# A change to a kernel

A Trainium2 kernel in raw Bass. Each change is traced through the code before it is run; then its result is given, and at the end why.

## The inputs

From the reference program:

~~~python
D_MODEL = 1024
BATCH = 1
SEQ = 256
DEPTH = 2
GRID_W = 64
CTX_LEN = 256
HEAD_DIM = 64
ATTN_HEADS = 8
KV_HEADS = 2
Q_PER_KV = ATTN_HEADS // KV_HEADS
ATTN_WIDTH = ATTN_HEADS * HEAD_DIM
KV_WIDTH = KV_HEADS * HEAD_DIM
WINDOW = 128
BLOCK = 128
FOURIER_GROUPS = 4
FOURIER_GROUP_DIM = 64
FOURIER_WIDTH = FOURIER_GROUPS * FOURIER_GROUP_DIM
CONV_GROUPS = 4
CONV_WIDTH = 256
CONV_TAPS = 3
MIX_WIDTH = ATTN_WIDTH + FOURIER_WIDTH + CONV_WIDTH
PROJ_SIZES = (ATTN_WIDTH, KV_WIDTH, KV_WIDTH, ATTN_WIDTH,
              FOURIER_WIDTH, FOURIER_WIDTH,
              CONV_WIDTH, CONV_WIDTH, CONV_WIDTH, CONV_WIDTH)
PROJ_WIDTH = 2 * ATTN_WIDTH + 2 * KV_WIDTH + 2 * FOURIER_WIDTH + 4 * CONV_WIDTH
ROPE_FREQS = HEAD_DIM // 4
ROPE_BASE = 10000.0
NORM_EPS = 1e-6
N_EVEN = (DEPTH + 1) // 2
N_ODD = DEPTH // 2
N_MOD = 9
D_FF = 2816
EPS = 1e-6
DA_HEADS = 4
DA_HD = 64
DA_VD = 2 * DA_HD
ML_HEADS = 4
ML_QK = 64
ML_V = 128
ML_CONV = 3
GLA_HEADS = 4
GLA_K = 128
CHUNK = 64
def setup_inputs(seed=0):
    out = dict(first_inputs(seed))
    for name, value in second_inputs(seed + 1).items():
        if name != "x":
            out[name + "_2"] = value
    return out
def setup_inputs(seed=0):
    import zlib
    import numpy as np
    out = dict(_drawn_inputs(seed))
    spreads = {}
    factors = {'b_mod': 3.092,
     'sink': 21.561,
     'conv_b': 8.0,
     'mlstm_conv_b_2': 3.831,
     'mlstm_norm_g_2': 3.322}
    for name, (base, spread) in spreads.items():
        noise = np.random.default_rng([zlib.crc32(name.encode()), seed]).standard_normal(out[name].shape)
        drawn = base * np.exp(spread * noise) if base else spread * noise
        out[name] = jnp.asarray(drawn.astype(out[name].dtype))
    for name, factor in factors.items():
        out[name] = (out[name] * factor).astype(out[name].dtype)
    return out
~~~

## The kernel

This version passes the check below. Parts that the changes do not touch are left out, as marked.

~~~python
import math
from contextlib import ExitStack
import numpy as np
import concourse.bass as bass
from concourse import mybir
F32 = mybir.dt.float32
U32 = mybir.dt.uint32
F32R = mybir.dt.float32r
ALU = mybir.AluOpType
ACT = mybir.ActivationFunctionType
AX = mybir.AxisListType
P = 128
D = 1024
KC = D // P
SEQ = 256
CTX = 256
NT = SEQ + CTX
TT = NT // P
# ... lines 19 to 31 left out
GLA_HEADS = 4
CHUNK = 64
LAM_INIT = 0.8 - 0.6 * math.exp(-0.3 * 0)
GLA_TAU = 16.0
STAGE = 2
RING = 4
DEEP = 4
LEAD = 3
# ... lines 40 to 96 left out
        self.kind, self.rises, self.kw, self.start = kind, rises, kw, {}
    def at(self, name, k=0):
        return self.start.get(name, 0) + k
# ... lines 100 to 114 left out
def plan():
    ph = []
    def add(kind, rises, **kw):
        ph.append(Phase(kind, rises, **kw))
# ... lines 119 to 125 left out
    def gemm(w, col0, n, evac, tok=(0, NT), src="h", ks=(KC,), row0=0, fed=True, peel=False, sumsq=None, hper=0, order=tuple(range(KC)), rises=None, **kw):
        per = 2 if evac == "tok" else len(ks)
        r = gemm_rises(n, per, evac, fed, sumsq, (tok[1] - tok[0]) // SEQ)
        for name, count in (rises or {}).items():
            r[name] = r.get(name, 0) + count
        host = None
        if hper:
            host, hosted = take(hper * (n // 4))
            r.update(hosted)
        add("gemm", r, hper=hper, host=host, order=order, w=w, col0=col0, n=n, evac=evac, tok=tok, src=src, ks=ks,
            per=per, step=2 if evac == "tok" else 4, row0=row0, fed=fed, peel=peel or not fed or sumsq == "resid", sumsq=sumsq, **kw)
# ... lines 137 to 159 left out
    for l in range(DEPTH):
        both = l < DEPTH - 1
# ... lines 162 to 175 left out
        else:
            gemm(("w_in", l), 0, 4, "copy", tok=(0, nt), dst=0, extra="post_c",
                 rises={"rstd_ready": 1, "added": 4, "presq": 3, "pre_added": 2})
            gemm(("w_in", l), 768, 4, "copy", tok=(0, nt), dst=6, extra="sum_c", rises={"presq": 1, "ms_sum": 1, "rms_ready": 1, "diag_ready": 1})
            gemm(("w_in", l), 1280, 4, "copy", tok=(0, nt), dst=10, extra="pre_c", norm=(1, 0), first=0, done=(0, 0, 0),
                 rises={"rstd_ready": 1, "t_ready": 8, "hi_ready": 6, "h_ready": 4})
            add("gates", {"gates_done": 1}, nt=nt)
            gemm(("w_in", l), 1792, 4, "copy", tok=(0, nt), dst=14, extra="pre_c", norm=(1, 0), first=4, done=(8, 6, 4),
                 rises={"hi_ready": 2, "h_ready": 4})
# ... lines 185 to 194 left out
        if both:
            gemm(("w_out", l), 0, 4, "post", tok=(0, nt), dst=0, l=l, sumsq="y", hper=4, order=OUT_ORDER, clear=True, adds=4,
                 rises={"sq_used": 4, "sums_clear": 1})
# ... lines 198 to 200 left out
        else:
            gemm(("w_out", l), 0, 4, "post", tok=(0, nt), dst=0, l=l, sumsq="y", hper=2, order=OUT_ORDER, clear=True, adds=4, extra="sum_ctx2", norm=(2, 0), first=-3, done=(0, 0, 0),
                 rises={"sq_used": 4, "sums_clear": 1, "ms_sum": 1, "rms_ready": 1, "diag_ready": 1, "rstd_ready": 1, "presq": 4, "pre_added": 2, "t_ready": 2})
# ... lines 204 to 206 left out
    for l in range(DEPTH):
        last = l == DEPTH - 1
        if l:
            modvec(1, l, (0, 1, 2))
        def ffn(i, nt, hpers):
            w = ("ffn_w_in_2", l, i)
            if (l, i) == (0, 0):
                add("head", {"unit_done": 4, "w_hi": 4, "w_ready": 4, "c_done": 2, **{f"bank_free{b}": 1 for b in range(4)}, "ms_sum": 2, "rms_ready": 2,
# ... lines 215 to 218 left out
            for half in range(2):
                if (l, i, half) == (0, 0, 0):
                    gemm(w, 2 * P, 2 * FH - 4, "swiglu", tok=(0, nt), dst=2, hper=hpers[0])
                    modvec(1, 0, (0,), (1,))
                else:
                    gemm(w, half * FH * P, 2 * FH, "swiglu", tok=(0, nt), dst=0, hper=hpers[2 * half])
                gemm(("ffn_w_out_2", l, i), 0, KC, "resid", tok=(0, nt), src="g", ks=(6, 5), row0=half * FH, l=l, g=2 * i,
                     sumsq="resid" if half else None, fed=not (last and i and half), peel=i and half, hper=hpers[2 * half + 1])
# ... lines 227 to 233 left out
        if l == 0:
            gemm(w, 0, 8, "copy", dst=0, hper=2)
            add("rotary", {"roped2": 1, "lam_e": 1}, half=0)
            gemm(w, 1024, 2, "tok", dst="vda")
            add("rotary", {"roped2": 1}, half=1)
            gemm(w, 1536, 4, "copy", dst=8, hper=2)
            add("presplit", {"small_hi": 1, "small_lo": 1, "lam_ready": 1}, l=l)
            gemm(w, 2048, 2, "tok", dst="vm")
            add("rows", {"gate_rows": 1, "gate_bias": 1, "gate_ln": 1, "rows_ready": 1})
            gemm(w, 2560, 4, "copy", dst=12, fed=False, hper=2)
# ... lines 244 to 248 left out
            gemm(("even_w_out_2", 0), 0, 8, "resid", l=l, g=1, sumsq="resid")
        else:
            add("presplit", {"small_hi": 1, "small_lo": 1}, l=l)
            gemm(w, 0, 4, "copy", tok=(0, SEQ), dst=0)
            add("decay_gates", {"lr_done": 1, "lr_sb": 1, "z_done": 8, "z_sb": 8})
# ... lines 254 to 263 stand in the diff
    norm("final", SEQ)
    add("store", {"out_T": 4, "out_sb": 4})
    total = {}
    for p in ph:
        p.start = dict(total)
        for k, v in p.rises.items():
            total[k] = total.get(k, 0) + v
    return ph, total
def build_program(nc, t, const, out):
    phases, total = plan()
    seen = {}
    with ExitStack() as stack:
        def sb(name, shape, dt=F32):
            return stack.enter_context(nc.sbuf_tensor(name, shape, dt))
        sizes = {"resid": KC * NT, "big": 24 * NT, "hT": KC * NT, "mixT": KC * NT, "vtok": TT * D + TT * ML_HEADS, "stage": STAGE * KC * P,
                 "scr": 2 * RING * KC * P, "modw": 2 * KC * SEG,
# ... lines 280 to 286 left out
        def over(name, base, at, shape, dt=F32):
            return nc.alloc_sbuf_tensor_at(name, shape, dt, offset=base_of[base] + 4 * at)
        resid = over("resid", "resid", 0, [P, KC, NT])
        big = over("big", "big", 0, [P, 24 * NT])
        big3 = big[:, :].rearrange("p (c n) -> p c n", n=NT)
        vtok = over("vtok", "vtok", 0, [P, TT, D])
        vda = over("vda", "vtok", 0, [P, TT, 4, P])
        vm = over("vm", "vtok", TT * 4 * P, [P, TT, 4, P + 1])
        hT = over("hT", "hT", 0, [P, KC, NT])
        mixT = over("mixT", "mixT", 0, [P, KC, NT])
        stage = over("stage", "stage", 0, [P, STAGE, KC, P])
        scr = over("scr", "scr", 0, [P, 2 * RING * KC * P])
        modw = over("modw", "modw", 0, [P, 2, KC, SEG])
        deep = over("deep", "modw", 0, [P, DEEP, KC, P])
        wgate_p = [over(f"wgate_{n}", "big", (20 + 2 * i) * NT, [P, KC, P], F32R) for i, n in enumerate(("hi", "lo"))]
        wlr_p = [over(f"wlr_{n}", at, 0, [P, KC, 64], F32R) for n, at in (("hi", "wfbd"), ("lo", "svec"))]
        h_hi = over("h_hi", "hT", 0, [P, KC, NT], F32R)
        h_lo = over("h_lo", "mixT", 0, [P, KC, NT], F32R)
        g_hi = over("g_hi", "big", 0, [P, 12, NT], F32R)
        g_lo = over("g_lo", "big", 12 * NT, [P, 12, NT], F32R)
        w_hi = over("w_hi", "scr", 0, [P, RING, KC, P], F32R)
        w_lo = over("w_lo", "scr", 4096, [P, RING, KC, P], F32R)
# ... lines 309 to 318 left out
        ps = stack.enter_context(nc.psum_tensor("ps", [P, 8, BANK], F32))
        epsc = sb("epsc", [P, 1])
# ... lines 321 to 335 left out
        small = sb("small", [P, 256])
# ... lines 337 to 341 left out
        def S(name):
            if name not in sems:
                sems[name] = stack.enter_context(nc.semaphore(name))
            return sems[name]
        def up(ins, name, times=1, by=1):
            seen[name] = seen.get(name, 0) + times * by
            return ins.then_inc(S(name), by)
# ... lines 349 to 358 left out
        ident = C("ident")
# ... lines 360 to 383 left out
        def turns(eng, n, step, peel=False):
# ... lines 385 to 418 left out
        def sp_setup(eng, p):
            vectors(eng, rows1, ROWS1)
            eng.dma_start(ident, const[:, 0:P]).then_inc(S("rows_in"), 16)
# ... lines 422 to 453 left out
        def sp_segment(eng, p, i, per_turn, x):
# ... lines 455 to 464 left out
            eng.dma_start(modb[0:2, par, :], b[l:l + 1, cols].broadcast_to([2, SEG])).then_inc(mod_full[par], 16)
# ... lines 466 to 475 left out
        def sp_four(eng, p, w, cols, segments=False):
# ... lines 477 to 492 left out
        def sp_gemm(eng, p):
            k = p.kw
            w, ks, u0, per, step = weight(k["w"]), k["ks"], p.at("unit_done"), k["per"], k["step"]
# ... lines 496 to 498 left out
            for i, js, _ in turns(eng, k["n"], step):
                for j in js:
                    for s in range(per):
                        u = u0 + j * per + s
                        slot, full, _, again = arrival(u)
                        if u >= STAGE:
                            eng.wait_ge(S("w_ready"), i * (step * per) + (u - again + 1))
# ... lines 506 to 518 left out
        def sp_store(eng, p):
            for tile in range(2):
                for half in range(2):
                    eng.wait_ge(S("out_sb"), 2 * tile + half + 1)
                    eng.dma_start(out[tile * P:(tile + 1) * P, half * 512:half * 512 + 512],
                                  vtok[:, tile, half * 512:half * 512 + 512]).then_inc(S("out_written"), 16)
            eng.wait_ge(S("out_written"), 64)
        mm, tr = nc.tensor.matmul, nc.tensor.transpose
# ... lines 527 to 590 left out
        def pe_post_sums(eng, p, v, used, ready, k):
            eng.wait_ge(S("sq_used"), used)
            pe_half_sums(v, [sqsum[:, v * SEQ:(v + 1) * SEQ]], True, False)
            eng.wait_ge(S("sq_ready"), ready)
# ... lines 595 to 672 left out
        def pe_gemm(eng, p):
            k = p.kw
            a, b = k["tok"]
            ks, u0, per, step, evac = k["ks"], p.at("unit_done"), k["per"], k["step"], k["evac"]
# ... lines 677 to 679 left out
            def weights(i, u):
                eng.wait_ge(S("w_ready"), i * (step * per) + (u + 1))
# ... lines 682 to 812 left out
        def act_cross(eng, p):
            l, u0, used = p.kw["l"], p.at("unit_done"), p.at("sq_used")
            def keep(half, k):
                cols = slice(half * SEQ, (half + 1) * SEQ)
                eng.wait_ge(S("unit_done"), u0 + k + 1) if half else eng.wait_ge(S("x_done"), p.at("x_done", k + 1))
# ... lines 818 to 847 left out
        def act_head(eng, p):
# ... lines 849 to 858 left out
            def gate(half, q):
                cols, bank = slice(half * SEQ, (half + 1) * SEQ), 2 * q + 1 - half
                eng.wait_ge(S("c_done"), p.at("c_done", q + 1)) if half else eng.wait_ge(S("unit_done"), u0 + 2 * q + 2)
# ... lines 862 to 884 left out
        def act_split(eng, u, i=0, turn=0, rounds=1):
            slot, full, arrived, _ = arrival(u, i, turn)
            eng.wait_ge(full, arrived)
            if u >= RING:
                eng.wait_ge(S("unit_done"), i * turn + (u - RING + 1))
            up(act(w_hi[:, u % RING], slot, ACT.Copy), "w_hi", rounds)
        def act_feed(eng, p, units=range(LEAD)):
            for s in units:
                act_split(eng, p.at("unit_done") + s)
        def act_high(p, c, x, nt, **kw):
            up(act(h_hi[:, c, 0:nt], x, ACT.Copy, **kw), "hi_ready")
        def act_presplit(eng, p):
# ... lines 897 to 899 left out
            eng.wait_ge(S("unit_done"), p.at("unit_done"))
            if p.kw["l"] == 0:
                eng.wait_ge(S("roped2"), p.at("roped2"))
                eng.wait_ge(S("lam_e"), p.at("lam_e"))
                up(act(small[:, 162:164], small[:, 160:162], ACT.Exp), "lam_ready")
            up(act(parts[0][:, :, :], w[:, :, :], ACT.Copy), "small_hi")
        def act_gemm(eng, p):
            k = p.kw
            a, b = k["tok"]
            n = b - a
            u0, per, step, evac = p.at("unit_done"), k["per"], k["step"], k["evac"]
            turn = per * step
            if p.at("decayed"):
                eng.wait_ge(S("decayed"), p.at("decayed"))
            for i, js, rounds in turns(eng, k["n"], step, peel=k["peel"]):
                for j in js:
                    for x in splits(p, i, j, rounds):
                        if rounds > 1:
# ... lines 918 to 925 stand in the diff
                        act(small[:, 212:213], epsc[:, :], ACT.Sqrt)
                    if evac == "swiglu" and j % 2 == 0:
                        eng.wait_ge(S("unit_done"), i * turn + (u0 + j + 1))
                        eng.wait_ge(S(f"bank_free{j + 1}"), p.at(f"bank_free{j + 1}") + i)
                        up(act(sg[:, j // 2, 0:n], ps[:, j, 0:n], ACT.Silu), f"bank_free{j}", rounds)
                    elif evac == "tok":
                        eng.wait_ge(S("unit_done"), i * turn + (u0 + 2 * j + 2))
                        up(act(tok_dst(k, i, j, 0), tok_out(j, 0), ACT.Copy), f"bank_free{2 * j}", rounds)
                    elif evac == "copy" and j % 2 and not k["sumsq"]:
                        eng.wait_ge(S("unit_done"), i * turn + (u0 + j + 1))
                        up(act(gemm_dst(k, i, j, n), ps[:, j, 0:n], ACT.Copy), f"bank_free{j}", rounds)
                    if evac == "post":
                        eng.wait_ge(S("unit_done"), u0 + j + 1)
                        act_square(eng, p, ps[:, j, 0:n], i, j, rounds)
                        for v in range(n // SEQ):
                            last = act_post_half(eng, p, k["l"], j, k["dst"] + j, v)
                        up(last, f"bank_free{j}")
                    elif k["sumsq"] and i * step + j == k["n"] - 1:
                        act(small[:, 212:213], epsc[:, :], ACT.Sqrt)
# ... lines 945 to 951 left out
                    elif k["sumsq"]:
# ... lines 953 to 959 left out
        def tok_dst(k, i, j, half):
            tiles = slice(2 * half, 2 * half + 2)
            if k["dst"] == "vtok":
                return vtok[:, tiles, bass.ds(i * (2 * SEQ) + (k["dst0"] + j) * SEQ, SEQ)].rearrange("p a (g n) -> p a g n", n=P)
            return {"vda": vda, "vm": vm}[k["dst"]][:, tiles, 2 * j:2 * j + 2, 0:P]
        def gemm_dst(k, i, j, n):
            return big[:, bass.ds(i * (4 * NT) + (k["dst"] + j) * NT, n)]
        def act_store(eng, p):
            for g in (1, 3):
                eng.wait_ge(S("out_T"), g + 1)
                eng.wait_ge(S("out_sb"), g)
                up(act(vtok[:, g // 2, (g % 2) * 512:(g % 2) * 512 + 512], ps[:, g, :], ACT.Copy), "out_sb")
        V = nc.vector
        def link(ins):
            chain["dve"] += 1
            ins.then_inc(S("dve_chain"), 1)
            nc.vector.wait_ge(S("dve_chain"), chain["dve"])
        def dve_setup(eng, p):
            for z in (svec[:, :, :, :], wfbd[:, :, :], modb[:, :, :], wgate[:, :, :], gateb[:, :], wlr[:, :, :]):
                V.memset(z, 0.0).then_inc(S("zeroed"), 1)
            V.memset(epsc[:, :], EPS).then_inc(S("eps_set"), 1)
# ... lines 981 to 1086 left out
        def dve_pre_half(eng, p, v, m, n, after_first=None):
# ... lines 1088 to 1115 left out
        def dve_head(eng, p):
# ... lines 1117 to 1128 left out
            def gated(half, q):
                cols, bank, n = slice(half * SEQ, (half + 1) * SEQ), 2 * q + 1 - half, 2 * (1 - half) + q + 1
                eng.wait_ge(S("sg_half"), p.at("sg_half", n))
                if half == 0:
                    eng.wait_ge(S("unit_done"), u0 + 2 * q + 2)
# ... lines 1134 to 1172 left out
        def dve_split(eng, u, i=0, turn=0, rounds=1):
            eng.wait_ge(S("w_hi"), i * turn + (u + 1))
            up(V.tensor_tensor(w_lo[:, u % RING], arrival(u)[0], w_hi[:, u % RING].bitcast(F32), ALU.subtract), "w_ready", rounds)
        def dve_feed(eng, p, units=range(LEAD)):
            for s in units:
                dve_split(eng, p.at("unit_done") + s)
# ... lines 1179 to 1185 left out
        def dve_gemm(eng, p):
            k = p.kw
            a, b = k["tok"]
            n = b - a
            u0, per, step, evac = p.at("unit_done"), k["per"], k["step"], k["evac"]
            turn = per * step
            def evacuate(i, j, rounds):
                if evac == "post" or evac in ("copy", "swiglu") and (j % 2) != (evac == "swiglu"):
                    return
                eng.wait_ge(S("unit_done"), i * turn + (u0 + j * per + per))
                if evac == "swiglu":
# ... lines 1197 to 1199 left out
                    cols = bass.ds(i * (2 * NT) + (k["dst"] + j // 2) * NT, n)
# ... lines 1201 to 1205 left out
                elif evac == "resid":
                    gate = modA[2 + k["l"]][:, :, :, :].rearrange("p s c v -> p (s c v)")
                    for v in range(n // SEQ):
# ... lines 1209 to 1213 left out
                        if k["sumsq"] and i * step + j == k["n"] - 1 and (v + 1) * SEQ < n:
                            up(last, "half_evac")
                    up(last, f"bank_free{j}", rounds)
                elif evac == "tok":
# ... lines 1218 to 1220 left out
            for i, js, rounds in turns(eng, k["n"], step, peel=k["peel"]):
                for j in js:
# ... lines 1223 to 1225 left out
                    for x in splits(p, i, j, rounds):
                        if rounds > 1:
                            dve_split(eng, u0 + x, i, turn, rounds)
                        else:
                            dve_split(eng, u0 + i * turn + x)
# ... lines 1231 to 1236 stand in the diff
                        dve_extra(eng, p, j)
        def pool_sums(eng, p, n, items, step):
            if p.at("ms_sum"):
                eng.wait_ge(S("ms_sum"), p.at("ms_sum"))
            up(nc.gpsimd.memset(sqsum[:, :], 0.0), "sums_clear")
            eng.wait_ge(S("sums_clear"), p.at("sums_clear", 1))
            for i, js, rounds in turns(eng, items - 1, step):
                for j in js:
                    eng.wait_ge(S("sq_ready"), i * step + (p.at("sq_ready") + j + 1))
                    if p.at("sq_used") + j:
                        eng.wait_ge(S("sq_used"), i * step + (p.at("sq_used") + j))
# ... lines 1248 to 1251 left out
        def pool_add_square(eng, p, cols, slot, ready, used):
            eng.wait_ge(S("sq_ready"), ready)
# ... lines 1254 to 1262 left out
        def pool_cross(eng, p):
            ready, used = p.at("sq_ready"), p.at("sq_used")
            for k in range(3):
                pool_add_square(eng, p, slice(0, SEQ), k % 2, ready + k + 1, used + k)
            pool_add_square(eng, p, slice(SEQ, NT), 0, ready + 5, used + 3)
            pool_pairs(eng, p)
            for k in (1, 2):
                pool_add_square(eng, p, slice(SEQ, NT), k % 2, ready + 5 + k, used + 3 + k)
        def pool_head(eng, p):
            pool_pairs(eng, p)
        def pool_gemm(eng, p):
            k = p.kw
            if k["evac"] == "post":
                n = k["tok"][1] - k["tok"][0]
                if k.get("extra") == "sum_ctx2":
                    pool_pairs(eng, p)
                if k["clear"]:
                    eng.wait_ge(S("unit_done"), p.at("unit_done", 1))
# ... lines 1281 to 1287 left out
            elif p.kw["sumsq"]:
                eng.wait_ge(S("unit_done"), p.at("unit_done", 1))
# ... lines 1290 to 1301 left out
        def conv3(x, y, taps, w, bias, sets, done=None):
# ... lines 1303 to 1307 left out
            ins = G.tensor_tensor(y[:, :, 0:SEQ - 1], y[:, :, 0:SEQ - 1], tap2[:, :, 1:SEQ], ALU.add)
# ... lines 1309 to 1405 left out
        def act_mix1(eng, p):
# ... lines 1407 to 1423 left out
            def exps(n):
# ... lines 1425 to 1428 left out
                up(act(probs[:, n % 4, 0:kt * P], ps[:, n % 4, 0:kt * P], ACT.Exp, bias=nm[:, n:n + 1], scale=HD ** -0.5,
                       accum_out=rsum[:, n:n + 1]), "probs_raw")
# ... lines 1431 to 1552 left out
        ssq = small[:, 168:200]
# ... lines 1554 to 1680 left out
        def act_even(eng, p):
            evacuated(eng, p)
            def exps(i):
# ... lines 1684 to 1687 left out
                for c in range(2):
                    n = 2 * i + c
                    b = 2 * (i % 3) + c
                    up(act(probs2[:, b, 0:kt * P], ps[:, b, 0:kt * P], ACT.Exp, bias=nm[:, n:n + 1], scale=HD ** -0.5,
                           accum_out=rsum[:, n:n + 1]), "probs_raw")
# ... lines 1693 to 1722 left out
            def square_mem(h):
                eng.wait_ge(S("mem_done"), p.at("mem_done", 2 * h + 2))
                for tile in range(TT):
# ... lines 1726 to 1728 left out
                    act(junk, mtok[:, tile, h, :], ACT.Square, accum_out=ssq[:, 16 + 4 * tile + h:17 + 4 * tile + h]).then_inc(S("act_chain"), 1)
# ... lines 1730 to 1792 left out
        def dve_even(eng, p):
# ... lines 1794 to 1863 left out
            for j in range(8):
# ... lines 1865 to 1869 left out
                if j == 2:
                    dve_feed(eng, p, (0, 1))
                if j == 5:
                    dve_feed(eng, p, (2,))
            eng.wait_ge(S("roots"), p.at("roots", 1))
            up(V.reciprocal(ssq[:, 0:16], ssq[:, 0:16]), "rstds")
            memory(7)
            eng.wait_ge(S("roots"), p.at("roots", 2))
            up(V.reciprocal(ssq[:, 16:32], ssq[:, 16:32]), "rstds")
            eng.wait_ge(S("rstds"), p.at("rstds", 2))
            rs = ssq[:, 16:32].rearrange("p (t h) -> p t h", h=4)
            for h in range(ML_HEADS):
                m = mtok[:, :, h, :]
                up(V.tensor_tensor(m, m, rs[:, :, h].unsqueeze(2).broadcast_to([P, TT, P]), ALU.mult), "mem_normed")
            for h in range(DA_HEADS):
                eng.wait_ge(S("hi_ready"), p.at("hi_ready", h + 1))
                up(V.scalar_tensor_tensor(h_lo[:, h, :], ps[:, h, :], small[:, 165:166], h_hi[:, h, :].bitcast(F32), ALU.mult, ALU.subtract), "h_ready")
            eng.wait_ge(S("osig"), p.at("osig", 1))
            for h in range(ML_HEADS):
                eng.wait_ge(S("mem_T"), p.at("mem_T", h + 1))
                up(V.scalar_tensor_tensor(mixT[:, 4 + h, :], ps[:, 4 + h, :], cols2[:, ML_G + h:ML_G + h + 1], big3[:, 12 + h, :], ALU.mult, ALU.mult),
# ... lines 1891 to 1894 left out
        def pool_even(eng, p):
            evacuated(eng, p)
            up(G.memset(vm[:, :, :, P:P + 1], 1.0), "ones_set")
            for c in range(4):
                w = [cols2[:, MCONV_W + tap * 4 + c:MCONV_W + tap * 4 + c + 1] for tap in range(3)]
                conv3(big3[:, 8 + c, :], big3[:, 16 + c, :], (convt[:, 0, :], convt[:, 1, :]), w, cols2[:, MCONV_B + c:MCONV_B + c + 1], 2,
                      "conv_lin" if c == 3 else None)
            eng.wait_ge(S("rstds"), p.at("rstds", 1))
# ... lines 1903 to 1914 stand in the diff
        bend, blast, eblast = small[:, 0:8], small[:, 32:64], small[:, 64:96]
        STREAMS = [(d, h) for d in range(2) for h in range(GLA_HEADS)]
        def pe_decay_gates(eng, p):
            for name in ("bank_free4", "bank_free5", "bank_free6", "bank_free7", "mod_sum0", "mod_sum1", "mod_kept"):
# ... lines 1919 to 1921 left out
            for i, (d, h) in enumerate(STREAMS):
                if i >= 4:
                    eng.wait_ge(S("z_sb"), p.at("z_sb", i - 3))
                r = slice(32 * d, 32 * d + 16)
                up(mm(ps[:, 4 + i % 4, :], wgla[r, h * P:h * P + P], lrT[r, :], start=True, stop=True), "z_done")
# ... lines 1927 to 1933 stand in the diff
                    last = tr(ps[:, i % 4, a * P:a * P + P], ckd[:, i, a * P:a * P + P], ident)
                up(last, "ckd_T")
            for i, (d, h) in enumerate(STREAMS):
                eng.wait_ge(S("ckd_sb"), p.at("ckd_sb", i + 1))
                if i >= 4:
                    eng.wait_ge(S("st_sb"), p.at("st_sb", i - 3))
                for a in range(2):
                    last = mm(ps[:, 4 + i % 4, 0:SEQ], ckdT[:, i, a * P:a * P + P], vtok[:, 2 + a, h * SEQ:h * SEQ + SEQ], start=a == 0, stop=a == 1)
                up(last, "st_done")
            for i, (d, h) in enumerate(STREAMS):
# ... lines 1944 to 1951 stand in the diff
                              start=True, stop=True)
                up(last, "a_done")
            eng.wait_ge(S("xkd_sb"), p.at("xkd_sb", 8))
            eng.wait_ge(S("a_sb"), p.at("a_sb", 8))
            for i, (d, h) in enumerate(STREAMS):
# ... lines 1957 to 1977 stand in the diff
                    for a in range(2):
                        last = tr(ps[:, 4 + h, half * SEQ + a * P:half * SEQ + a * P + P], otok[:, a, h, half * P:half * P + P], ident)
                up(last, "o_T")
        def act_decay_gates(eng, p):
            eng.wait_ge(S("lr_done"), p.at("lr_done", 1))
            up(act(lrT, ps[0:64, 4, :], ACT.Copy), "lr_sb")
        def act_decays(eng, p, j):
            if p.kw["decays"] == "k" and j == 0:
                eng.wait_ge(S("z_sb"), p.at("z_sb"))
                for d in range(2):
                    alink(act(softplus[d], gates_of(d), ACT.Abs))
            if p.kw["decays"] == "k" and j in (1, 2):
                alink(act(softplus[j - 1], softplus[j - 1], ACT.Exp, scale=-1.0))
            if p.kw["decays"] == "k" and j == 3:
# ... lines 1992 to 2026 stand in the diff
        def dve_decay_gates(eng, p):
            for i in range(8):
                eng.wait_ge(S("z_done"), p.at("z_done", i + 1))
                up(V.tensor_scalar(big3[:, 16 + i, :], ps[:, 4 + i % 4, :], cols2[:, GLA_B + i:GLA_B + i + 1], None, ALU.add), "z_sb")
        def dve_decays(eng, p, j):
            d = p.kw["decays"]
            eng.wait_ge(S("la_ln"), p.at("la_ln"))
            for h in (2 * j, 2 * j + 1):
                i = 4 * d + h
                z = big3[:, 16 + i, :].rearrange("p (s n) -> p s n", s=2)
                link(V.scalar_tensor_tensor(z, z, 0.0, softplus[d][:, 2 * h:2 * h + 2, :], ALU.min, ALU.subtract))
                back = slice(None, None, -1) if d else slice(None)
                bc, bx = big3[:, 16 + i, SEQ:NT], big3[:, 16 + i, 0:SEQ]
                V.tensor_tensor_scan(bc[:, back], ones[:, 0:SEQ], bc[:, back], 0.0, ALU.mult, ALU.add)
                link(V.tensor_tensor_scan(bx[:, back], restart[:, d, :][:, back], bx[:, back], 0.0, ALU.mult, ALU.add))
                end = bc[:, 0:1] if d else bc[:, SEQ - 1:SEQ]
# ... lines 2043 to 2086 stand in the diff
                up(V.scalar_tensor_tensor(mixT[:, c, 0:SEQ], ps[:, 4 + c // 2, c % 2 * SEQ:c % 2 * SEQ + SEQ], cols2[:, GLA_G + c % 2:GLA_G + c % 2 + 1],
                                          big3[:, 8 + c, 0:SEQ], ALU.mult, ALU.mult), "o_gated")
                if c:
                    dve_low(eng, p, c - 1, c - 1, SEQ)
            dve_low(eng, p, KC - 1, KC - 1, SEQ)
        def pool_odd(eng, p):
            evacuated(eng, p)
            up(G.memset(amask, 0.0), "masked")
# ... lines 2095 to 2099 left out
        def _(eng):
            run(eng, {"cross": pool_cross, "head": pool_head, "squares": pool_squares, "gemm": pool_gemm, "mix1": pool_mix1, "even": pool_even, "odd": pool_odd})
        @block.sync
        def _(eng):
            run(eng, {"setup": sp_setup, "mask": sp_mask, "cross": sp_cross, "head": sp_head, "mod": sp_mod, "gemm": sp_gemm, "store": sp_store})
        @block.tensor
        def _(eng):
            run(eng, {"setup": pe_setup, "cross": pe_cross, "head": pe_head, "constants": pe_constants, "load": pe_load, "mod": pe_mod, "norm": pe_norm, "gemm": pe_gemm,
                      "mix1": pe_mix1, "rows": pe_rows_of_gates, "decay_gates": pe_decay_gates, "even": pe_even, "odd": pe_odd, "store": pe_store})
        @block.scalar
        def _(eng):
            run(eng, {"setup": act_setup, "cross": act_cross, "head": act_head, "load": act_load, "squares": act_squares, "feed": act_feed, "presplit": act_presplit, "gates": act_gates, "rows": act_rows_of_gates, "decay_gates": act_decay_gates, "norm": act_norm, "gemm": act_gemm,
                      "mix1": act_mix1, "even": act_even, "odd": act_odd, "store": act_store})
        @block.vector
        def _(eng):
            run(eng, {"setup": dve_setup, "cross": dve_cross, "head": dve_head, "constants": dve_constants, "load": dve_load, "feed": dve_feed, "presplit": dve_presplit, "rotary": dve_rotary, "rows": dve_rows_of_gates, "decay_gates": dve_decay_gates, "mod": dve_mod, "modvec": dve_modvec, "norm": dve_norm,
                      "gemm": dve_gemm, "mix1": dve_mix1, "even": dve_even, "odd": dve_odd, "store": dve_store})
    for name, n in total.items():
        assert seen.get(name, 0) == n, (name, seen.get(name, 0), n)
# ... lines 2119 to 2159 left out
~~~

## The check

Each version is built for the chip and then run in the instruction-level simulator with its race detector on. The run must end, and the outputs must be finite and agree with the reference within bounds. A version can fail by a data race, a semaphore race, a deadlock, NaN or inf, wrong values, a read of memory that it has not written, or a refusal by the build. The simulator fills memory that was never written with NaN and refuses most reads of bytes that still belong to an earlier tile.

## Change 1, to the kernel above

~~~diff
--- before.py
+++ after.py
@@ -254,10 +254,11 @@
             gemm(w, 512, 4, "copy", dst=4, decays="k", rises={"la_ln": 1})
             gemm(w, 1024, 2, "tok", dst="vtok", dst0=0, decays=0, rises={"la_ln": 1, "decayed": 4})
             gemm(w, 1536, 2, "tok", dst="vtok", dst0=2, decays=1, rises={"decayed": 4})
-            gemm(w, 2048, 8, "copy", tok=(0, SEQ), dst=8, fed=False)
-            add("odd", {"cums": 8, "c_exp": 8, "ckd": 8, "ckd_T": 8, "ckd_sb": 8, "st_done": 8, "st_sb": 8, "masked": 1,
-                        "x_exp": 8, "e_exp": 1, "x_in": 8, "xkd_T": 8, "xkd_sb": 8, "a_done": 8, "a_sb": 8,
-                        "u_done": 24, "u_sb": 24, "o_done": 4, "r_silu": 1, "o_sq": 8, "o_roots": 1, "o_normed": 4, "o_T": 4,
+            gemm(w, 2048, 8, "copy", tok=(0, SEQ), dst=8, fed=False, decays="x",
+                 rises={"c_exp": 8, "k_exp": 8, "cums": 8, "x_exp": 7, "q_exp": 7, "ckd": 7, "k_in": 7})
+            add("odd", {"x_exp": 1, "q_exp": 1, "ckd": 1, "k_in": 1, "ckd_T": 8, "ckd_sb": 8, "st_done": 8, "st_sb": 8, "masked": 1,
+                        "e_exp": 1, "x_in": 8, "q_in": 8, "xkd_T": 8, "xkd_sb": 8, "a_done": 8, "a_sb": 8,
+                        "u_done": 24, "u_sb": 24, "o_done": 8, "r_silu": 1, "o_sq": 8, "o_roots": 1, "o_normed": 4, "o_T": 4,
                         "o_gated": 8, **out_rises}, l=l)
             gemm(("odd_w_out_2", 0), 0, 8, "resid", tok=(0, SEQ), l=l, g=1, sumsq="resid")
         ffn(1, SEQ if last else NT, (0, 0, 0, 0) if last else (2, 4, 2, 0))
@@ -918,8 +919,10 @@
                             act_split(eng, u0 + x, i, turn, rounds)
                         else:
                             act_split(eng, u0 + i * turn + x)
-                    if "decays" in k:
+                    if k.get("decays") in ("k", 0, 1):
                         act_decays(eng, p, j)
+                    if k.get("decays") == "x":
+                        act_stream(eng, p, i * step + j)
                     if k.get("extra") == "sum_ctx2" and j == 0:
                         for q in range(4):
                             act_pair_square(eng, p, 1, q)
@@ -1231,6 +1234,8 @@
                     evacuate(i, j, rounds)
                     if k.get("decays") in (0, 1):
                         dve_decays(eng, p, j)
+                    if k.get("decays") == "x":
+                        dve_stream(eng, p, i * step + j)
                     if seg is not None:
                         dve_cols(eng, p, i, k["hper"], seg, rounds)
                     if "extra" in k:
@@ -1903,12 +1908,11 @@
             rs = ssq[:, 0:16].rearrange("p (t h) -> p t h", h=4)
             up(G.tensor_tensor(atok, atok, rs.unsqueeze(3).broadcast_to([P, TT, 4, P]), ALU.mult), "att_normed")
         lrT = diag[0:64, :]
-        ckd = scr[:, 512:2560].rearrange("p (i n) -> p i n", n=SEQ)
-        ckdT = scr[:, 2560:4608].rearrange("p (i n) -> p i n", n=SEQ)
-        state = scr[:, 4608:6656].rearrange("p (i n) -> p i n", n=SEQ)
+        ckd = big3[:, 16:24, SEQ:NT]
+        ckdT = scr[:, 3072:5120].rearrange("p (i n) -> p i n", n=SEQ)
+        state = big3[:, 16:24, SEQ:NT]
         amask = big3[:, 8:16, SEQ:NT]
         otok = big[:, 16 * NT:20 * NT].rearrange("p (a h e) -> p a h e", a=2, h=GLA_HEADS)
-        ojunk = big[:, 20 * NT:20 * NT + SEQ]
         softplus = [big3[:, 8:16, SEQ:NT], big3[:, 8:16, 0:SEQ]]
         def gates_of(d):
             return big3[:, 16 + 4 * d:20 + 4 * d, :].rearrange("p c (s n) -> p (c s) n", s=2)
@@ -1927,7 +1931,7 @@
         def pe_odd(eng, p):
             evacuated(eng, p)
             for i, (d, h) in enumerate(STREAMS):
-                eng.wait_ge(S("ckd"), p.at("ckd", i + 1))
+                eng.wait_ge(S("ckd"), p.at("ckd", i - 6))
                 if i >= 4:
                     eng.wait_ge(S("ckd_sb"), p.at("ckd_sb", i - 3))
                 for a in range(2):
@@ -1944,8 +1948,9 @@
                 eng.wait_ge(S("x_in"), p.at("x_in", i + 1))
                 eng.wait_ge(S("xkd_sb"), p.at("xkd_sb", i - 3)) if i >= 4 else eng.wait_ge(S("ckd_sb"), p.at("ckd_sb", 8))
                 for a in range(2):
-                    last = tr(ps[:, i % 4, a * P:a * P + P], hT[:, i, a * P:a * P + P], ident)
+                    last = tr(ps[:, i % 4, a * P:a * P + P], hT[:, i, SEQ + a * P:SEQ + a * P + P], ident)
                 up(last, "xkd_T")
+                eng.wait_ge(S("q_in"), p.at("q_in", i + 1))
                 eng.wait_ge(S("a_sb"), p.at("a_sb", i - 3)) if i >= 4 else eng.wait_ge(S("st_sb"), p.at("st_sb", 8))
                 for a in range(2):
                     last = mm(ps[:, 4 + i % 4, a * P:a * P + P], mixT[:, i, SEQ + a * P:SEQ + a * P + P], mixT[:, i, a * P:a * P + P],
@@ -1957,21 +1962,27 @@
                 for a in range(2):
                     mm(ps[:, h, a * SEQ:a * SEQ + SEQ], amask[:, i, a * P:a * P + P], vtok[:, a, h * SEQ:h * SEQ + SEQ],
                        start=d + a == 0, stop=False, skip_group_check=True)
+            def rows_of(d, st):
+                c = 3 - st if d else st
+                return c, slice(64 * (c % 2), 64 * (c % 2) + 64), c // 2
             for st in range(4):
-                for i, (d, h) in enumerate(STREAMS):
-                    c = 3 - st if d else st
-                    r, a, n = slice(64 * (c % 2), 64 * (c % 2) + 64), c // 2, 8 * st + i
+                for h in range(GLA_HEADS):
+                    m = 4 * st + h
                     if st:
-                        eng.wait_ge(S("u_sb"), p.at("u_sb", n - 7))
-                    last = mm(ps[r, h, a * SEQ:a * SEQ + SEQ], mixT[:, i, c * CHUNK:c * CHUNK + CHUNK], state[:, i, :],
-                              start=False, stop=True, skip_group_check=True)
+                        eng.wait_ge(S("u_sb"), p.at("u_sb", 2 * (m - 4) + 2))
+                    for d in range(2):
+                        c, r, a = rows_of(d, st)
+                        last = mm(ps[r, h, a * SEQ:a * SEQ + SEQ], mixT[:, 4 * d + h, c * CHUNK:c * CHUNK + CHUNK], state[:, 4 * d + h, :],
+                                  start=False, stop=True, skip_group_check=True)
+                        if st == 3:
+                            up(last, "o_done")
                     if st < 3:
-                        if n >= 4:
-                            eng.wait_ge(S("u_sb"), p.at("u_sb", n - 3))
-                        up(mm(ps[:, 4 + n % 4, 0:SEQ], hT[r, i, SEQ + a * P:SEQ + a * P + P], vtok[r, a, h * SEQ:h * SEQ + SEQ],
-                              start=True, stop=True), "u_done")
-                    elif d:
-                        up(last, "o_done")
+                        if m >= 2:
+                            eng.wait_ge(S("u_sb"), p.at("u_sb", 2 * (m - 2) + 2))
+                        for d in range(2):
+                            c, r, a = rows_of(d, st)
+                            up(mm(ps[:, 4 + 2 * (h % 2) + d, 0:SEQ], hT[r, 4 * d + h, a * P:a * P + P], vtok[r, a, h * SEQ:h * SEQ + SEQ],
+                                  start=True, stop=True), "u_done")
             for h in range(GLA_HEADS):
                 eng.wait_ge(S("o_normed"), p.at("o_normed", h + 1 if h < 2 else 4))
                 for half in range(2):
@@ -1992,35 +2003,41 @@
                 up(act(softplus[0], softplus[0], ACT.Ln, bias=1.0), "la_ln")
             if p.kw["decays"] == 0 and j == 0:
                 up(act(softplus[1], softplus[1], ACT.Ln, bias=1.0), "la_ln")
+        def act_x_exps(p, i):
+            b = big3[:, 16 + i, 0:SEQ]
+            up(act(hT[:, i, SEQ:NT], hT[:, i, SEQ:NT], ACT.Exp), "x_exp")
+            up(act(b, b, ACT.Exp, scale=1.0 / GLA_TAU), "q_exp")
+        def act_stream(eng, p, i):
+            if i == 0:
+                eng.wait_ge(S("decayed"), p.at("decayed"))
+                eng.wait_ge(S("unit_done"), p.at("unit_done"))
+            up(act(ckd[:, i, :], ckd[:, i, :], ACT.Exp, bias=bend[:, i:i + 1], scale=-1.0 / GLA_TAU), "c_exp")
+            up(act(mixT[:, i, SEQ:NT], big3[:, 16 + i, 0:SEQ], ACT.Exp, scale=-1.0 / GLA_TAU), "k_exp")
+            if i:
+                eng.wait_ge(S("cums"), p.at("cums", i))
+                act_x_exps(p, i - 1)
         def act_odd(eng, p):
             evacuated(eng, p)
             eng.wait_ge(S("decayed"), p.at("decayed"))
-            for i in range(8):
-                up(act(ckd[:, i, :], big3[:, 16 + i, SEQ:NT], ACT.Exp, bias=bend[:, i:i + 1], scale=-1.0 / GLA_TAU), "c_exp")
+            eng.wait_ge(S("cums"), p.at("cums"))
+            act_x_exps(p, 7)
             for i in range(8):
                 eng.wait_ge(S("ckd_T"), p.at("ckd_T", i + 1))
                 up(act(ckdT[:, i, :], ps[:, i % 4, 0:SEQ], ACT.Copy), "ckd_sb")
-            for i in range(8):
-                b = big3[:, 16 + i, 0:SEQ]
-                act(mixT[:, i, 0:SEQ], b, ACT.Exp, scale=1.0 / GLA_TAU)
-                act(mixT[:, i, SEQ:NT], b, ACT.Exp, scale=-1.0 / GLA_TAU)
-                eng.wait_ge(S("cums"), p.at("cums", i + 1))
-                up(act(hT[:, i, 0:SEQ], hT[:, i, 0:SEQ], ACT.Exp), "x_exp")
             up(act(eblast, blast, ACT.Exp), "e_exp")
             for i in range(8):
                 eng.wait_ge(S("xkd_T"), p.at("xkd_T", i + 1))
-                up(act(hT[:, i, SEQ:NT], ps[:, i % 4, 0:SEQ], ACT.Copy), "xkd_sb")
+                up(act(hT[:, i, 0:SEQ], ps[:, i % 4, 0:SEQ], ACT.Copy), "xkd_sb")
+            act_feed(eng, p)
             up(act(big3[:, 8:16, 0:SEQ], big3[:, 8:16, 0:SEQ], ACT.Silu), "r_silu")
+            act(small[:, 212:213], epsc[:, :], ACT.Sqrt)
             for h in range(GLA_HEADS):
-                eng.wait_ge(S("o_done"), p.at("o_done", h + 1))
+                eng.wait_ge(S("o_done"), p.at("o_done", 2 * h + 2))
                 for a in range(2):
-                    n = 2 * h + a
-                    if n:
-                        eng.wait_ge(S("o_sq"), p.at("o_sq", n))
-                    up(act(ojunk, ps[:, h, a * SEQ:a * SEQ + SEQ], ACT.Square, accum_out=ssq[:, n:n + 1]), "o_sq")
+                    up(act(big3[:, 20 + h, a * SEQ:a * SEQ + SEQ], ps[:, h, a * SEQ:a * SEQ + SEQ], ACT.Square,
+                           accum_out=ssq[:, 2 * h + a:2 * h + a + 1]), "o_sq")
             eng.wait_ge(S("o_sq"), p.at("o_sq", 8))
             up(act(ssq[:, 0:8], ssq[:, 0:8], ACT.Sqrt, scale=1.0 / (2 * P), bias=epsc[:, :]), "o_roots")
-            act_feed(eng, p)
             for c in range(KC):
                 eng.wait_ge(S("o_gated"), p.at("o_gated", c + 1))
                 act_high(p, c, mixT[:, c, 0:SEQ], SEQ)
@@ -2043,44 +2060,58 @@
                 ends = bx.rearrange("p (c k) -> p c k", k=CHUNK)[:, :, 0 if d else CHUNK - 1]
                 V.tensor_scalar(blast[:, 4 * i:4 * i + 4], ends, 1.0 / GLA_TAU, None, ALU.mult)
                 up(V.tensor_scalar(bend[:, i:i + 1], end, 1.0 / GLA_TAU, None, ALU.mult), "decayed")
+        def dve_keys(eng, p, i, ready):
+            h = i % 4
+            eng.wait_ge(S("c_exp"), p.at("c_exp", ready))
+            up(V.tensor_tensor(ckd[:, i, :], ckd[:, i, :], big3[:, 4 + h, SEQ:NT], ALU.mult), "ckd")
+            eng.wait_ge(S("k_exp"), p.at("k_exp", ready))
+            up(V.tensor_tensor(mixT[:, i, SEQ:NT], big3[:, 4 + h, 0:SEQ], mixT[:, i, SEQ:NT], ALU.mult), "k_in")
+        def dve_stream(eng, p, i):
+            if i == 0:
+                eng.wait_ge(S("decayed"), p.at("decayed"))
+                eng.wait_ge(S("unit_done"), p.at("unit_done"))
+            bx = big3[:, 16 + i, 0:SEQ]
+            up(V.scalar_tensor_tensor(hT[:, i, SEQ:NT].rearrange("p (c k) -> p c k", k=CHUNK), bx.rearrange("p (c k) -> p c k", k=CHUNK),
+                                      -1.0 / GLA_TAU, blast[:, 4 * i:4 * i + 4].unsqueeze(2).broadcast_to([P, 4, CHUNK]),
+                                      ALU.mult, ALU.add), "cums")
+            if i:
+                dve_keys(eng, p, i - 1, i)
         def dve_odd(eng, p):
             evacuated(eng, p)
-            eng.wait_ge(S("decayed"), p.at("decayed"))
-            for i in range(8):
-                bx = big3[:, 16 + i, 0:SEQ]
-                up(V.scalar_tensor_tensor(hT[:, i, 0:SEQ].rearrange("p (c k) -> p c k", k=CHUNK), bx.rearrange("p (c k) -> p c k", k=CHUNK),
-                                          -1.0 / GLA_TAU, blast[:, 4 * i:4 * i + 4].unsqueeze(2).broadcast_to([P, 4, CHUNK]),
-                                          ALU.mult, ALU.add), "cums")
-            for i, (d, h) in enumerate(STREAMS):
-                eng.wait_ge(S("c_exp"), p.at("c_exp", i + 1))
-                up(V.tensor_tensor(ckd[:, i, :], ckd[:, i, :], big3[:, 4 + h, SEQ:NT], ALU.mult), "ckd")
+            dve_keys(eng, p, 7, 0)
+            def queries(i):
+                h = i % 4
+                eng.wait_ge(S("x_exp"), p.at("x_exp", i - 6))
+                up(V.tensor_tensor(hT[:, i, SEQ:NT], big3[:, 4 + h, 0:SEQ], hT[:, i, SEQ:NT], ALU.mult), "x_in")
+                eng.wait_ge(S("q_exp"), p.at("q_exp", i - 6))
+                up(V.scalar_tensor_tensor(mixT[:, i, 0:SEQ], big3[:, h, 0:SEQ], P ** -0.5, big3[:, 16 + i, 0:SEQ], ALU.mult, ALU.mult), "q_in")
+            queries(0)
+            queries(1)
             for i in range(8):
                 eng.wait_ge(S("st_done"), p.at("st_done", i + 1))
                 up(V.tensor_copy(state[:, i, :], ps[:, 4 + i % 4, 0:SEQ]), "st_sb")
+                if i + 2 < 8:
+                    queries(i + 2)
             eng.wait_ge(S("masked"), p.at("masked", 1))
-            for i, (d, h) in enumerate(STREAMS):
-                eng.wait_ge(S("x_exp"), p.at("x_exp", i + 1))
-                V.scalar_tensor_tensor(mixT[:, i, 0:SEQ], big3[:, h, 0:SEQ], P ** -0.5, mixT[:, i, 0:SEQ], ALU.mult, ALU.mult)
-                V.tensor_tensor(mixT[:, i, SEQ:NT], big3[:, 4 + h, 0:SEQ], mixT[:, i, SEQ:NT], ALU.mult)
-                up(V.tensor_tensor(hT[:, i, 0:SEQ], big3[:, 4 + h, 0:SEQ], hT[:, i, 0:SEQ], ALU.mult), "x_in")
             for i, (d, h) in enumerate(STREAMS):
                 eng.wait_ge(S("a_done"), p.at("a_done", i + 1))
                 up(V.copy_predicated(amask[:, i, :].rearrange("p (a q) -> p a q", a=2),
                                      gmask[:, d, :].bitcast(U32).unsqueeze(1).broadcast_to([P, 2, P]),
                                      ps[:, 4 + i % 4, 0:SEQ].rearrange("p (a q) -> p a q", a=2)), "a_sb")
+            dve_feed(eng, p)
             eng.wait_ge(S("e_exp"), p.at("e_exp", 1))
             for st in range(3):
-                for i, (d, h) in enumerate(STREAMS):
-                    c, n = 3 - st if d else st, 8 * st + i
-                    eng.wait_ge(S("u_done"), p.at("u_done", n + 1))
-                    up(V.scalar_tensor_tensor(state[:, i, :], state[:, i, :], eblast[:, 4 * i + c:4 * i + c + 1], ps[:, 4 + n % 4, 0:SEQ],
-                                              ALU.mult, ALU.add), "u_sb")
+                for h in range(GLA_HEADS):
+                    eng.wait_ge(S("u_done"), p.at("u_done", 2 * (4 * st + h) + 2))
+                    for d in range(2):
+                        i, c = 4 * d + h, 3 - st if d else st
+                        up(V.scalar_tensor_tensor(state[:, i, :], state[:, i, :], eblast[:, 4 * i + c:4 * i + c + 1], ps[:, 4 + 2 * (h % 2) + d, 0:SEQ],
+                                                  ALU.mult, ALU.add), "u_sb")
             eng.wait_ge(S("o_roots"), p.at("o_roots", 1))
             link(V.reciprocal(ssq[:, 0:8], ssq[:, 0:8]))
             for h in range(GLA_HEADS):
                 up(V.tensor_tensor(otok[:, :, h, :], ps[:, h, :].rearrange("p (a e) -> p a e", a=2),
                                    ssq[:, 2 * h:2 * h + 2].unsqueeze(2).broadcast_to([P, 2, SEQ]), ALU.mult), "o_normed")
-            dve_feed(eng, p)
             eng.wait_ge(S("r_silu"), p.at("r_silu", 1))
             for c in range(KC):
                 eng.wait_ge(S("o_T"), p.at("o_T", c // 2 + 1))
~~~

### Trace

1. Hunks in order.
 - Plan: the `w, 2048` gemm gains `decays="x"` and rises c_exp/k_exp/cums 8, x_exp/q_exp/ckd/k_in 7. `odd` keeps one each of the last four, adds q_in 8, and o_done becomes 8.
 - act_gemm and dve_gemm: `act_stream` and `dve_stream` are called per item.
 - Views: `ckd` and `state` both become `big3[:, 16:24, SEQ:NT]`, `ckdT` becomes `scr[:, 3072:5120]`, `ojunk` goes.
 - pe_odd: ckd count, transposes from hT's upper half, q_in wait, paired directions, u banks `4 + 2 * (h % 2) + d`.
 - ACT: exps split up, xkd copied to hT's lower half, feed earlier, squares into `big3[:, 20 + h]`.
 - DVE: keys and queries split, feed earlier, u loop paired.

2. Counts. In the gemm, item i gives cums i+1, c_exp i+1, k_exp i+1. For i = 1..7 ACT also gives x_exp and q_exp for stream i-1, and DVE gives ckd and k_in: 7 each. Stream 7 follows in `odd`. This matches the plan. o_done is raised for each d at `st == 3`: 4 × 2 = 8. u_done is 3 × 4 × 2 = 24, and u_sb the same. q_in is two calls plus six inside the state loop: 8.

3. Do the streams get a static index? `ckd[:, i, :]` and an `up` without `rounds` need a Python integer and single trips. The gemm has n=8, step=4, `fed=False`, so peel is true. The body of `turns` is left out. The printed code compares `i * step + j == k["n"] - 1` for resid gemms of the same 8 items with peel through sumsq, which also needs integers. Two turns with one peeled agree with that.

4. Does the gemm still read what the streams overwrite? It has `tok=(0, SEQ)`, so its operands are columns 0:256 of h_hi (hT) and h_lo (mixT). The streams write `hT[:, i, SEQ:NT]` and `mixT[:, i, SEQ:NT]`. The previous gemm read all 512 columns, and both engines at i == 0 execute `wait_ge(S("unit_done"), p.at("unit_done"))`, the count of all its units. TensorE matmuls complete in program order, so those reads are over. The printed part does not show the operand slice of pe_gemm.

5. Stream handoff.
 - i=0: ACT turns ckd[0] into its exp in place, then writes k_exp from bx0. DVE reads bx0 and raises cums to 1.
 - i=1: ACT waits cums 1, exponentiates hT[0] upper, then overwrites bx0 with the query factor. DVE's read of bx0 is over through cums. DVE waits c_exp 1 and k_exp 1 before its keys for stream 0.
 - i=7: ACT waits cums 7 and handles stream 6; DVE handles keys 6.
 - In `odd`: ACT waits `p.at("cums")` = 8, then stream 7. `dve_keys(eng, p, 7, 0)` waits c_exp 8 and k_exp 8.
 bend and blast are made before `decayed` reaches 8, which both wait for.

6. Can the gemm deadlock? ACT at item i needs cums i, which DVE gives at item i-1; DVE at item i-1 needs c_exp i-1, which ACT gave at item i-2. DVE item i-1 also needs units up to i-1, whose splits ran about LEAD=3 items earlier on both engines. ACT's splits precede its stream wait in the item, and bank j is freed four items earlier. No cycle appears.

7. act_gemm first waits `decayed` 8, and DVE read it earlier itself, in ops that `link` makes it wait for. The key blocks 4..7 that ACT evacuated are ordered to DVE by la_ln and c_exp, later on ACT's queue.

8. ckd and state share bytes. PE waits `p.at("ckd", i - 6)`: start 7, so i=0 gives 1 and i=7 gives 8. All eight ckd transposes precede any st matmul, so `state[:, 0, :]` written after st_done 1 follows every PE read of ckd. ckdT lies in w_hi slot 3 and w_lo slot 0; its writer comes after `evacuated`, a helper left out that the same kind of scr overlay already needed.

9. Queries. x_exp and q_exp start at 7, so `i - 6` means i+1. q_in reads bx (lower half), untouched by state (upper half). PE's product reads keys in mixT upper; k_in itself has no waiter. DVE issues all k_in before q_in, and the Trainium skill's VectorE page describes the start of the next op as held until the pipe empties, while warning that this is no data fence for a read on the same engine. Here the reader is PE, after the semaphore of a later DVE op: with x_in between for stream 0, k_in 7 is followed by four query ops before q_in 1 and 2, and stream 7's query comes much later still.

10. Transposes. PE reads hT upper after x_in; ACT copies into hT lower, whose old h_hi data no one reads after the gemm. Banks 0..3 wait xkd_sb i-3, banks 4..7 wait a_sb i-3, and a at i=0 waits st_sb 8. DVE reaches st_sb 8 without needing PE beyond st_done 8, so no cycle.

11. Feed. ACT's feed follows xkd_T 8, DVE's follows a_done 8; PE issued all st reads of ckdT before either. DVE's feed waits only on w_hi from ACT, and ACT's e_exp came before its feed. Both proceed together. ckd and state no longer occupy scr, which is what makes the early feed safe.

12. Recurrence. m=0: o matmuls for both directions, then u into banks 4, 5. DVE waits u_done 2 and updates state 0 and 4. m=1: banks 6, 7. m=2: wait u_sb 2, banks 4, 5 again. m=4: wait u_sb 2 for head 0, then u_sb 6 for the banks. m=11: wait u_sb 16 and 20, banks 6, 7. m=12: wait u_sb 18, that is st 2, head 0. State is overwritten only after u_done, later in PE order than the o read. The two u matmuls use rows 0:64 and 64:128, different row tiles, which the PSUM page forbids in one bank; here `+ d` gives separate banks. The o pair uses different output partitions of one bank, allowed.

13. Tail. Square for head h, a=1, writes `big3[:, 20+h, SEQ:NT]`, which is state 4+h. Is that state dead? ACT waits o_done 2h+2, both final reads of that head; DVE's last update was awaited by PE through u_sb 18+2h. The a=0 half was bx, read by q_in before the a matmul. otok covers states 0..3 but is written after o_roots, which follows all eight o_done. Square outputs are now disjoint, so the dropped o_sq waits are not needed. act_high overwrites hT lower only after o_T and o_gated, past every u read.

14. Values: decay factors, the query scale P ** -0.5 and chunk rows match the old formulas; c and a come from `rows_of`. Operands are fp32 in SBUF with one PSUM input at most. Nothing found fails. The riskiest access is the square into the bytes of state 4+h, closed by `p.at("o_done", 2 * h + 2)`; the remaining doubt is in the unseen `turns` and `evacuated`. The forecast is a pass.

Verdict before the run: it passes the check (chance of passing: 87 in 100).

### Result

The version passed the check. It also gave the right result on a Trainium2 chip.

## Why change 1 passed

A near version failed with a data race:

~~~text
PsumBankConflict: PSUM bank conflict (core 0): Activation READ(ps) and the earlier DVE READ(ps) both use PSUM bank 0, partitions 0-31, and nothing orders them: the earlier instruction is DVE instruction #1771 and engine Activation is only synchronized with DVE instructions through #1766.
Prior Instruction I-17821 : DVE TensorCopy wait:S[o_done]>=2 out=[dt.float32@big_50_set+8192:[[12288, 128], [1, 256]]] in=[dt.float32@ps_set+256:[[4096, 128], [1, 256]]]  update:S[dve_chain]++1
[cut]
~~~

From that version to this one:

~~~diff
--- before.py
+++ after.py
@@ -2034,5 +2034,7 @@
             for h in range(GLA_HEADS):
                 eng.wait_ge(S("o_done"), p.at("o_done", 2 * h + 2))
-                up(act(big3[:, 20 + h, 0:SEQ], ps[:, h, 0:SEQ], ACT.Square, accum_out=ssq[:, 2 * h:2 * h + 1]), "o_sq")
+                for a in range(2):
+                    up(act(big3[:, 20 + h, a * SEQ:a * SEQ + SEQ], ps[:, h, a * SEQ:a * SEQ + SEQ], ACT.Square,
+                           accum_out=ssq[:, 2 * h + a:2 * h + a + 1]), "o_sq")
             eng.wait_ge(S("o_sq"), p.at("o_sq", 8))
             up(act(ssq[:, 0:8], ssq[:, 0:8], ACT.Sqrt, scale=1.0 / (2 * P), bias=epsc[:, :]), "o_roots")
@@ -2106,9 +2108,4 @@
                         up(V.scalar_tensor_tensor(state[:, i, :], state[:, i, :], eblast[:, 4 * i + c:4 * i + c + 1], ps[:, 4 + 2 * (h % 2) + d, 0:SEQ],
                                                   ALU.mult, ALU.add), "u_sb")
-            for h in range(GLA_HEADS):
-                eng.wait_ge(S("o_done"), p.at("o_done", 2 * h + 2))
-                link(V.tensor_copy(big3[:, 16 + h, 0:SEQ], ps[:, h, SEQ:NT]))
-                up(V.tensor_tensor_reduce(big3[:, 20 + h, SEQ:NT], big3[:, 16 + h, 0:SEQ], big3[:, 16 + h, 0:SEQ], 1.0, 0.0, ALU.mult, ALU.add,
-                                          ssq[:, 2 * h + 1:2 * h + 2]), "o_sq")
             eng.wait_ge(S("o_roots"), p.at("o_roots", 1))
             link(V.reciprocal(ssq[:, 0:8], ssq[:, 0:8]))
~~~

The fragile place is the sum of squares at the tail. Each head's output fills one PSUM bank, `ps[:, h, :]`. In the near version ACT squared `ps[:, h, 0:SEQ]` while DVE copied `ps[:, h, SEQ:NT]`, both released by the same `o_done` count `2 * h + 2`, with no wait between the two engines. The message names exactly that pair: a DVE TensorCopy with `S[o_done]>=2` reading from `ps_set+256`, and an Activation read in bank 0, with ACT synchronized with DVE only through #1766, not #1771.

The rule comes from the message and from the Trainium skill's PSUM page: two engines on one bank and quadrant collide, reads against reads and disjoint columns included. Chip behaviour of the near version: not run.

The passing version gives both halves to ACT through `for a in range(2)`, so one in-order queue reads the bank after PE has raised both `o_done` counts for the head. DVE next reads banks 0 to 3 in the `otok` multiply, behind `eng.wait_ge(S("o_roots"), p.at("o_roots", 1))`. ACT raises that only after `o_sq` 8, that is after 4 × 2 squares. The simulator pass and the separate chip run both agree.

The trace in hindsight. The forecast was right. Step 13 decided it, through `o_done` 2h+2 and "written after o_roots", but it followed the SBUF bytes only; it never asked which engines read banks 0 to 3 together, which is where the near version broke.

Step 9 is false in "k_in 7 is followed by four query ops before q_in 1 and 2": after the last key product only one op, x_in of stream 0, stands before the first q_in, and three before the second. The PE read of stream 7's keys still waits q_in 8, far later.

Steps 3, 4, 8 and 14 rested on left-out lines (`turns`, the operand slice of pe_gemm, `evacuated`). The passing run settles those doubts for the simulator.

To carry over. When a reduction over PSUM is split or moved between ACT and DVE, check for each bank that the two engines' reads are ordered by a semaphore, even where their columns are disjoint and both only read.
